# A change to a kernel

A Trainium2 kernel in Tile. Each change is traced through the code before it is run; then its result is given, and at the end why.

## The inputs

From the reference program:

~~~python
D_MODEL = 1024
BATCH = 1
SEQ = 1024
DEPTH = 1
DEC_BATCH = 1
DEC_SEQ = 32
PAST_LEN = 512
CHUNK = 64
N_META = 16
Q_BLOCK = 128
N_GROUPS = 4
GROUP_W = D_MODEL // N_GROUPS
HEAD_DIM = 64
N_HEADS = GROUP_W // HEAD_DIM
LRU_BLOCKS = 4
LRU_BW = GROUP_W // LRU_BLOCKS
LRU_C = 8.0
CONV_W = 4
D_FF = 2816
FFN_CONV = 3
ALPHA = (2.0 * DEPTH) ** 0.25
BETA_INIT = (8.0 * DEPTH) ** -0.25
LN_EPS = 1e-5
RMS_EPS = 1e-6
IN_SPLITS = (GROUP_W, GROUP_W,
             GROUP_W, GROUP_W, GROUP_W, N_HEADS,
             GROUP_W, GROUP_W, GROUP_W,
             GROUP_W, GROUP_W, GROUP_W, N_HEADS, N_HEADS, GROUP_W)
D_IN = 12 * GROUP_W + 3 * N_HEADS
STATE_NAMES = ('lru_conv', 'lru_h', 'fox_k', 'fox_v', 'fox_logf', 'sb_k', 'sb_v', 'dn_conv', 'dn_S', 'ffn_conv')
kernel_name = 'hybrid_streaming_encoder_step'
_first_inputs = setup_inputs
_narrow_inputs = setup_inputs
~~~

The reference program's inputs, by name, type and shape:

~~~text
x_prompt: float32 [1, 1024, 1024]
x_sample: float32 [1, 32, 1024]
state_lru_conv: float32 [1, 1, 3, 256]
state_lru_h: float32 [1, 1, 256]
cache_fox_k: float32 [1, 1, 512, 4, 64]
cache_fox_v: float32 [1, 1, 512, 4, 64]
cache_fox_logf: float32 [1, 1, 512, 4]
cache_sb_k: float32 [1, 1, 512, 4, 64]
cache_sb_v: float32 [1, 1, 512, 4, 64]
state_dn_conv: float32 [1, 1, 3, 768]
state_dn_S: float32 [1, 1, 4, 64, 64]
state_ffn_conv: float32 [1, 1, 2, 2816]
meta_tokens: float32 [16, 1024]
ln_in_g: float32 [1024]
ln_in_b: float32 [1024]
w_in: float32 [1, 1024, 3084]
b_in: float32 [1, 3084]
lru_conv_w: float32 [1, 4, 256]
lru_conv_b: float32 [1, 256]
lru_w_a: float32 [1, 4, 64, 64]
lru_b_a: float32 [1, 256]
lru_w_x: float32 [1, 4, 64, 64]
lru_b_x: float32 [1, 256]
lru_lambda: float32 [1, 256]
dn_conv_w: float32 [1, 4, 768]
dn_a_log: float32 [1, 4]
dn_dt_bias: float32 [1, 4]
dn_norm_g: float32 [1, 64]
grp_norm_g: float32 [1, 3, 256]
w_o: float32 [1, 1024, 1024]
ln1_g: float32 [1, 1024]
ln1_b: float32 [1, 1024]
ffn_w_in: float32 [1, 1024, 5632]
ffn_conv_w: float32 [1, 3, 2816]
ffn_conv_b: float32 [1, 2816]
ffn_w_out: float32 [1, 2816, 1024]
ln2_g: float32 [1, 1024]
ln2_b: float32 [1, 1024]
~~~

## The kernel

This version passes the check below. Parts that the changes do not touch are left out, as marked.

~~~python
# ... lines 1 to 5 stand in the diff
F32 = mybir.dt.float32
F32R = mybir.dt.float32r
I32 = mybir.dt.int32
AF = mybir.ActivationFunctionType
OP = mybir.AluOpType
AX = mybir.AxisListType
P = 128
D = 1024
NS = 32
NM = 16
SEQ = 1024
T = NS + NM + SEQ
# ... lines 18 to 22 left out
ALPHA = 2.0 ** 0.25
LN_EPS = 1e-5
RMS_EPS = 1e-6
NEG = -1e30
UW = 1080
TB = [(0, 48)] + [(48 + 128 * i, 128) for i in range(8)]
# ... lines 29 to 34 left out
def AP(t, offset, ap):
    return bass.AP(tensor=t.tensor, offset=t.offset + offset, ap=ap)
class Gen:
    def __init__(self, tc, ins, outs, ctx):
# ... lines 39 to 44 stand in the diff
        self.wp = tp("wp", 2)
        self.tp = tp("tp", 2)
        self.hp = tp("hp", 1)
        self.pp = tp("pp", 2, space=bass.MemoryType.PSUM)
        self.dp = tp("dp", 1, space=bass.MemoryType.DRAM)
    def nm(self, s):
        self.n += 1
        return f"{s}_{self.n}"
    def C(self, shape, name, dt=F32):
        return self.cp.tile(shape, dt, name=name, tag=name)
    def U(self, name="u", dt=F32, w=UW):
        t = self.up.tile([P, UW], dt, name=self.nm(name), tag="U")
        return t if w == UW else t[:, :w]
    def S(self, shape, tag, bufs=2, dt=F32):
        return self.tp.tile(shape, dt, name=self.nm(tag), tag=tag, bufs=bufs)
    def H(self, name, w=384, dt=F32):
        return self.hp.tile([P, 384], dt, name=self.nm(name), tag="h1", bufs=NH1)[:, :w]
    def S1(self, name, n=256):
        return self.tp.tile([P, 256], F32, name=self.nm(name), tag="s1", bufs=NS1)[:, :n]
    def PS(self, name="ps"):
        return self.pp.tile([P, 512], F32, name=self.nm(name), tag="ps", bufs=2)
# ... lines 66 to 72 stand in the diff
        r = self.nc.scalar.activation(out, in_, f, bias=bias, scale=scale, **k)
        if f in TABLES["all"]:
            assert f in TABLES[self.tab], (f, self.tab)
# ... lines 76 to 81 stand in the diff
                               reason="activation table")
    def table(self, name):
        ld = self.nc.scalar.preload_act_table_set(name).ins
# ... lines 85 to 87 left out
    def tt(self, out, a, b, op, eng=None):
        return (eng or self.nc.vector).tensor_tensor(out, a, b, op)
    def ts(self, out, a, s1, s2, op0, op1=None, eng=None):
        eng = eng or self.nc.vector
        if op1 is None:
            return eng.tensor_scalar(out, a, s1, None, op0)
        return eng.tensor_scalar(out, a, s1, s2, op0, op1)
    def stt(self, out, a, s, b, op0, op1, eng=None):
        return (eng or self.nc.vector).scalar_tensor_tensor(out, a, s, b, op0, op1)
    def mm(self, out, l, r, start, stop):
        return self.nc.tensor.matmul(out, l, r, start=start, stop=stop)
# ... lines 99 to 101 left out
    def rsqrt(self, out, v, tmp, eng=None):
        self.act(tmp, v, AF.Ln)
        self.act(out, tmp, AF.Exp, scale=-0.5)
# ... lines 105 to 113 left out
        for _ in range(3):
# ... lines 115 to 117 left out
    def consts(self):
        nc, I = self.nc, self.I
# ... lines 120 to 145 left out
        self.ones = self.C([P, P], "ones")
# ... lines 147 to 156 left out
        def pack(rows, parts, extra=0):
# ... lines 158 to 165 left out
        ps = self.PS()
# ... lines 167 to 174 left out
        ps = self.PS()
# ... lines 176 to 180 left out
        ps = self.PS()
# ... lines 182 to 207 left out
    def ln_in(self):
        nc, I = self.nc, self.I
        self.hT = [[self.U("hh", F32R, T) for _ in range(8)], [self.U("hl", F32R, T) for _ in range(8)]]
        for ci, (c0, cw) in enumerate(CH):
# ... lines 212 to 222 left out
            for f in range(8):
# ... lines 224 to 230 left out
                hi, lo = self.hT[0][f][:, c0:c0 + cw], self.hT[1][f][:, c0:c0 + cw]
                nc.vector.tensor_copy(hi, hs[:, :cw])
                self.tt(lo, hs[:, :cw], hi.bitcast(F32), OP.subtract, nc.gpsimd)
    def normalise(self, x, n):
        nc = self.nc
        st = self.S([P, 2, 6], "bst", 3)
# ... lines 237 to 243 left out
    def split_w(self, src, ap, n, m):
        nc = self.nc
        w = n * m
        st = self.wp.tile([P, 512], F32, name=self.nm("wst"), tag="wst", bufs=NWS)[:, :w]
        hi = self.wp.tile([P, 512], F32R, name=self.nm("whi"), tag="whi", bufs=NWH)[:, :w]
        lo = self.wp.tile([P, 512], F32R, name=self.nm("wlo"), tag="wlo", bufs=NWH)[:, :w]
        nc.sync.dma_start(st.rearrange("p (k m) -> p k m", k=n), ap)
        self.act(hi, st, AF.Copy)
        self.tt(lo, st, hi.bitcast(F32), OP.subtract, nc.gpsimd)
        return hi, lo
    def load_w(self, src, ld, row, nk, col):
        H, L = [], []
        for k0 in range(0, nk, 4):
            n = min(4, nk - k0)
            hi, lo = self.split_w(src, AP(src, (row + P * k0) * ld + col, [[ld, P], [P * ld, n], [1, P]]), n, P)
            for i in range(n):
# ... lines 260 to 269 stand in the diff
            self.mm(ps[:, :cw], whi[k], xh[k][:, c0:c0 + cw], k == 0, False)
            self.mm(ps[:, :cw], whi[k], xl[k][:, c0:c0 + cw], False, False)
            self.mm(ps[:, :cw], wlo[k], xh[k][:, c0:c0 + cw], False, k == n - 1)
    def proj(self, c, evac):
        whi, wlo = self.load_w(self.I["w_in"], 3084, 0, 8, c)
        for ci, (c0, cw) in enumerate(CH):
            ps = self.MM()
            self.dense_chunk(ps, whi, wlo, self.hT[0], self.hT[1], c0, cw)
            evac(ps, ci, c0, cw)
    def proj_t(self, key):
        nc, I, O = self.nc, self.I, self.O
# ... lines 281 to 297 stand in the diff
        self.vd[key] = dr
        nx = w - 256
        if nx:
            ex = self.ex[key] = self.C([P, 9, nx], "ex" + key)
            nc.vector.memset(ex, 0.0)
        bias = self.H("bias_v", w)
        o = 0
        for c, k in pieces:
            nc.sync.dma_start(bias[:, o:o + k], AP(I["b_in"], c, [[0, P], [1, k]]))
            o += k
        for tb, (t0, n) in enumerate(TB):
            ps = self.MM()
            for k in range(8):
                xh, xl = self.hT[0][k][:, t0:t0 + n], self.hT[1][k][:, t0:t0 + n]
                wh, wl = hi[k // 4][:, k % 4, :], lo[k // 4][:, k % 4, :]
# ... lines 313 to 334 left out
    def evac_pad(self, dst, pad, ps, ci, c0, cw, bias=None, f=AF.Identity):
# ... lines 336 to 343 left out
        ps = self.PS()
# ... lines 345 to 354 left out
        ps = self.PS()
# ... lines 356 to 370 left out
        self.act(e, z, AF.Exp, scale=-1.0)
# ... lines 372 to 400 left out
    def lru(self):
        nc = self.nc
        G3 = [(0, 359), (359, 358), (717, 358)]
        L = LP
        hs, st = [], []
# ... lines 406 to 443 left out
        for f in range(2):
# ... lines 445 to 447 left out
            self.proj(C_LRU_G + P * f, lambda ps, ci, c0, cw: self.act(g[:, c0:c0 + cw], ps[:, :cw], AF.Gelu_apprx_tanh,
                                                                     bias=b))
# ... lines 450 to 453 left out
        ps = self.PS()
        for tb, (t0, n) in enumerate(TB):
# ... lines 456 to 479 left out
        x, e, g, eg, el, hb, be, hb2 = (t[:, i] for i in range(8))
# ... lines 481 to 486 left out
        self.act(e, e, AF.Exp, scale=-1.0)
        self.act(e, e, AF.Ln, bias=1.0)
# ... lines 489 to 497 left out
        ps = self.PS()
# ... lines 499 to 510 left out
        ps = self.PS()
        self.mm(ps[:, 0:72], self.ones, gi, True, True)
        self.dn_G = self.C([P, 9, 2, 2], "dnG")
# ... lines 514 to 518 left out
    def dn_conv(self, idx):
        nc = self.nc
        L = LP
# ... lines 522 to 542 left out
    def cols(self, y, tb):
        if tb == 0:
            return [(y[:, 0:32], 0, 32), (y[:, 35:51], 32, 16)]
        t0 = TB[tb][0] + 3
        return [(y[:, t0:t0 + P], 0, P)]
    def dn_norms(self, ys):
        nc = self.nc
        ps = self.PS()
# ... lines 551 to 566 left out
        self.ts(r[:, :, 0, :], r[:, :, 0, :], 0.125, None, OP.mult)
        self.dn_ri = r
    def dn_begin(self):
        nc = self.nc
        h4 = lambda s: s.rearrange("p (h d) -> p h d", h=4)
        t0 = self.U("dn0", F32, 1024)
        w0 = t0[:, 512:704].rearrange("p (i t) -> p i t", i=4)
        self.KT, self.VB, self.qgT, self.MA = [h4(t0[:48, 0:256])], [h4(t0[:48, 256:512])], [w0[:, 0:2]], [None]
        self.wT0, self.xe0, self.A0 = w0[:, 2:4], h4(t0[:48, 704:896]), h4(t0[:64, 896:1024])
        self.M0 = self.U("dnM0", F32, 1024)[:64].rearrange("p (u t) -> p u t", u=32)
        nc.gpsimd.memset(self.M0, 0.0)
# ... lines 578 to 583 stand in the diff
            self.qgT += self.dn_blocks("qg", (2, P), 256)
        if tb % 2 == 1:
            self.MA += self.dn_blocks("dnMA", (4, 2, 64), 512)
        m, le = (self.m32, 32) if tb == 0 else (self.m64, 64)
        gm, dm = (self.S1(x, 4 * le).rearrange("p (h t) -> p h t", h=4) for x in ("gm", "dm"))
        leb = m[2][:, None, :].to_broadcast([P, 4, le])
        self.tt(gm, self.dn_g[:, tb, :, None].to_broadcast([P, 4, le]), leb, OP.mult, nc.gpsimd)
        ps = self.PS()
        self.mm(ps[:, :4 * le], m[1], gm, True, True)
        self.act(dm, ps[:, :4 * le].rearrange("p (h t) -> p h t", h=4), AF.Exp)
        self.tt(dm, dm, leb, OP.mult, nc.gpsimd)
        pa = self.PW()
# ... lines 596 to 607 left out
        kb, qh, qg = (w[:, i] for i in range(3))
# ... lines 609 to 614 left out
        pt = self.PW()
# ... lines 616 to 622 left out
        self.act(fT[:, 0:4, :n], v[:, 0, :, :n], AF.Copy)
        self.act(fT[:, 4:6, :n], v[:, 1, 0:2, :n], AF.Copy)
        self.act(self.qgT[tb][:, :, :n], v[:, 1, 2:4, :n], AF.Copy)
        pm = self.PW()
        for pr in range(2):
            for e in range(2):
                r = slice(64 * e, 64 * e + 64)
                for c0, cn in self.dn_chunks(tb):
                    o = pm[c0:c0 + cn, e, P * pr:P * pr + P].rearrange("p (m t) -> p m t", m=2)[:, :, :cn]
                    self.mm(o, fT[r, 4 + pr, c0:c0 + cn], fT[r, 2 * pr:2 * pr + 2, c0:c0 + cn], True, True)
        pv = pm.rearrange("p e (a m t) -> p e a m t", a=4, m=2)
        he = lambda a: a.rearrange("p (a e) t -> p e a t", e=2)
        for e in range(2):
# ... lines 636 to 641 stand in the diff
                for mi, dst in ((0, self.M0[q, 0:4]), (1, self.A0[q])):
                    self.tt(he(dst)[:, e, :, :cn], pv[q, e, 0:2, mi, :cn], he(dm)[q, e, :, :cn], OP.mult)
    def dn_substitute(self, mu, np_):
        nc = self.nc
        x = self.U("mx", F32, 1024)[:np_]
# ... lines 647 to 650 left out
        for j in range(31):
            a, b = 31 - j, j + 1
            tv = tmp[:, :a * b].rearrange("p (i c) -> p i c", i=a)
            self.tt(tv, mu[:, j + 1:, j:j + 1].to_broadcast([np_, a, b]),
# ... lines 655 to 657 left out
    def dn_wu(self, tb, e, r64):
# ... lines 659 to 662 left out
        kt, vb = self.KT[tb][:n], self.VB[tb][:n]
        self.tt(ke[:n], kt, bc(self.dn_be), OP.mult, nc.gpsimd)
        self.tt(kt, kt, bc(self.dn_el), OP.mult, nc.gpsimd)
        pu, pw = self.PS(), self.PW()
# ... lines 667 to 678 left out
        else:
            nc.vector.tensor_copy(self.wT[tb].rearrange("p a (c t) -> p c a t", c=2), wv[:, :, 0:2, :])
    def dn_solve0(self):
# ... lines 682 to 685 left out
        xt = self.U("xt", F32, 1024)[:64].rearrange("p (u t) -> p u t", u=32)
        nc.vector.transpose(xt.rearrange("p u t -> p t u"), x)
        e = self.xe0
        nc.gpsimd.memset(e, 0.0)
        for c0, cn in self.dn_chunks(0):
            r = slice(c0, c0 + cn)
            nc.gpsimd.tensor_copy(e[r, :, c0:c0 + cn], xt[r, 0:4, :cn])
# ... lines 693 to 703 stand in the diff
        xt = self.U("xt", F32, 1024).rearrange("p (u t) -> p u t", u=32)
        xn = self.U("xn", F32, 1024).rearrange("p (u t) -> p u t", u=32)
        nc.vector.transpose(xn.rearrange("p u s -> p s u"), x.rearrange("p t s -> p s t"))
        nc.vector.transpose(xt.rearrange("p u t -> p t u"), x)
        self.wT = [self.wT0]
        for i in range(2):
            self.wT += self.dn_blocks("wt", (2, P), 256)
            us = slice(16 * i, 16 * i + 16)
            xe = self.U("xe", F32, 1024).rearrange("p (u t) -> p u t", u=16)
            for g in range(4):
# ... lines 714 to 720 stand in the diff
                ra, rb = slice(64 * c, 64 * c + 32), slice(64 * c + 32, 64 * c + 64)
                for u in range(16):
                    tb, h = 1 + 4 * i + u // 4, u % 4
                    self.mm(py[rb, 32 * u:32 * u + 32], self.MA[tb][ra, h, 0, 32:64], xn[ra, 16 * i + u, :], True, True)
                self.act(y[rb], py[rb], AF.Copy, scale=-1.0)
            for c in range(2):
                ra, rb = slice(64 * c, 64 * c + 32), slice(64 * c + 32, 64 * c + 64)
                for u in range(16):
                    self.mm(px[ra, 32 * u:32 * u + 32], y[rb, 32 * u:32 * u + 32], xt[rb, 16 * i + u, :], True, True)
                nc.vector.tensor_copy(xe[ra, :, 32:64], px[ra].rearrange("p (u t) -> p u t", u=16))
            for b in range(4):
                self.dn_wu(1 + 4 * i + b, lambda r, h: xe[r, 4 * b + h, :], [slice(0, 64), slice(64, 128)])
    def dn_chain(self):
        nc, I = self.nc, self.I
# ... lines 735 to 737 left out
        half = [slice(0, 64), slice(64, 128)]
        S = ring[2]
        for e in range(2):
            nc.sync.dma_start(S[half[e], :, e, :], AP(I["state_dn_S"], 4096 * e, [[64, 64], [8192, 2], [1, 64]]))
        pa, pb = self.PW(), self.PW()
        ws, pos = pa[:, 0], [pa[:, 1], pb[:, 0]]
        pS = ws[:, 256:384].rearrange("p (a d) -> p a d", a=2)
        step = 0
        for tb, (t0, n) in enumerate(TB):
            po = pos[tb % 2]
            for ic, (c0, cn) in enumerate(self.dn_chunks(tb)):
                r = slice(c0, c0 + cn)
                if tb == 0 and ic == 1:
# ... lines 751 to 775 stand in the diff
                    for e in range(2):
                        h = 2 * pr + e
                        a = self.A0[r, h, :cn] if tb == 0 else self.MA[tb][r, h, 1, :]
                        self.mm(po[r, 64 * h:64 * h + 64], a, vb[r, h, :], S is None, S is None or e == 1)
                S = Sn
            self.dn_out(tb, po)
        self.dn_store(S, "p_dn_S")
    def dn_out(self, tb, po):
        nc = self.nc
        t0, n = TB[tb]
# ... lines 786 to 788 left out
        on = self.S1("on")[:n]
# ... lines 790 to 797 left out
        pt = self.PS()
        for pr in range(2):
# ... lines 800 to 807 left out
    def qk_proj(self, key):
        nc, O = self.nc, self.O
        cq, ck = (C_FQ, C_FK) if key == "f" else (C_SQ, C_SK)
        oname = "fox_k" if key == "f" else "sb_k"
        small = self.qS[key] = self.C([P, 2, 2, 32], "smq" + key)
        for pr in range(2):
            for isk in range(2):
                dr = self.dp.tile([2, P, T], F32R, name=f"scr{key}{pr}{isk}", tag=f"scr{key}{pr}{isk}")
                self.qk[key, pr, isk] = dr
                c = (ck if isk else cq) + P * pr
                o8 = (0 if key == "f" else 2) + pr
                bias = self.bin[c] if isk else self.bin8[:, o8:o8 + 1]
                def ev(ps, ci, c0, cw):
                    x = self.H("qx", 384)
                    hi = self.H("qhi", 384, F32R)
                    lo = self.H("qlo", 384, F32R)
                    self.act(x[:, :cw], ps[:, :cw], AF.Identity, bias=bias, scale=1.0 if isk else 0.125)
                    nc.vector.tensor_copy(hi[:, :cw], x[:, :cw])
                    self.tt(lo[:, :cw], x[:, :cw], hi[:, :cw].bitcast(F32), OP.subtract, nc.gpsimd)
                    for i, t in ((0, hi), (1, lo)):
                        nc.sync.dma_start(dr[i, :, c0:c0 + cw].bitcast(F32), t[:, :cw].bitcast(F32))
                    if ci == 0:
                        self.ts(small[:, isk, pr, :], x[:, 0:32], 1.0, None, OP.mult, eng=nc.gpsimd)
                    if not isk:
                        return
                    po = self.PS()
                    ks = self.H("ks", 384).rearrange("p (b d) -> p b d", b=3)
                    o = 0
                    tbs = CHTB[ci]
                    for i, tb in enumerate(tbs):
                        n = TB[tb][1]
                        self.tr(po[:n, P * i:P * i + P], x[:, o:o + n])
                        o += n
                    i0 = 0
                    if ci == 0:
                        nc.scalar.copy(ks[:48, 0, :], po[:48, 0:P])
                        i0 = 1
                        nc.scalar.dma_start(AP(O["s_" + oname], P * pr, [[256, NS], [1, P]]), ks[:NS, 0, :])
                        nc.scalar.dma_start(AP(O["p_" + oname], P * pr, [[256, NM], [1, P]]), ks[NS:48, 0, :])
                    nc.scalar.copy(ks[:, i0:, :], po[:, P * i0:3 * P].rearrange("p (b d) -> p b d", d=P))
                    r0 = NM + P * (tbs[i0] - 1)
                    nc.scalar.dma_start(AP(O["p_" + oname], r0 * 256 + P * pr, [[256, P], [P * 256, 3 - i0], [1, P]]),
                                        ks[:, i0:, :])
                self.proj(c, ev)
    def fox_logf(self):
        nc, I, O = self.nc, self.I, self.O
# ... lines 854 to 858 left out
        self.act(e, e, AF.Exp, scale=-1.0)
        self.act(e, e, AF.Ln, bias=1.0)
# ... lines 861 to 869 left out
        nf = self.U("nf")
# ... lines 871 to 883 left out
        self.nfd = self.dp.tile([4, T], F32, name="nfd", tag="nfd")
# ... lines 885 to 906 left out
        for key, op in (("f", OP.is_gt), ("s", OP.is_ge)):
# ... lines 908 to 910 left out
    def load_v(self, key):
# ... lines 912 to 914 left out
        vs, vm = (v0[:r, 260 * i:260 * i + 260].rearrange("p (h d) -> p h d", h=4)[:, :, :vw] for i, r in ((0, 32), (1, 16)))
        vt = [self.U("v" + key, F32, 4 * 4 * vw).rearrange("p (b h d) -> p b h d", b=4, h=4) for _ in range(2)]
# ... lines 917 to 926 left out
    def stacked(self, key, h):
        nc = self.nc
        pr, h2 = divmod(h, 2)
        r = slice(64 * h2, 64 * h2 + 64)
        q = self.U("qst", F32R, T)
        kh = self.U("kst", F32R, T)
        kl = self.U("klt", F32R, T)
        dq, dk = self.qk[key, pr, 0], self.qk[key, pr, 1]
        b = lambda a: a.bitcast(F32)
        for half in range(2):
            o = slice(64 * half, 64 * half + 64)
            nc.sync.dma_start(b(q[o, 32:T]), b(dq[half, r, 32:T]))
            nc.sync.dma_start(b(kh[o, 32:T]), b(dk[0, r, 32:T]))
            nc.sync.dma_start(b(kl[o, 32:T]), b(dk[1, r, 32:T]))
        return q, kh, kl
# ... lines 942 to 951 stand in the diff
            e = min(s + 512, w)
            d0, d1 = max(s, q0 - k0), min(e, q0 - k0 + n)
            diag = b == j and d0 < d1
            self.mm(z[:n, s:e], q[:, q0:q0 + n], kh[:, k0 + s:k0 + e], True, False)
# ... lines 956 to 962 stand in the diff
        vs, vm, vt, _ = V
        x = self.PS()
        o = x[32:48, 256:256 + vw] if j == 0 else x[:, 256:256 + vw]
# ... lines 966 to 976 stand in the diff
            if key == "f":
# ... lines 978 to 986 stand in the diff
            rc = rc[32:48] if j == 0 else rc
            nc.vector.reciprocal(rc, o[:, 64:65])
            self.ts(dst, o[:, 0:64], rc, None, OP.mult)
        else:
            nc.vector.tensor_copy(dst, o)
    def attn(self, key):
        nc = self.nc
        V = self.load_v(key)
# ... lines 995 to 1009 stand in the diff
        for kb in range(a, b + 1):
            w = 16 if kb == 0 else P
# ... lines 1012 to 1050 stand in the diff
        vw = 65 if key == "f" else 64
        kc = self.U("kc", F32, 1024).rearrange("p (b d) -> p b d", b=4)
        nc.scalar.dma_start(kc, I[kn].rearrange("a b (n p) h d -> p (a b n) (h d)", p=P))
# ... lines 1054 to 1056 left out
        for b in range(4):
            nc.scalar.dma_start(vc[:, b, :, 0:64], I[vn].rearrange("a b (n p) h d -> (a b n) p h d", p=P)[b])
        kT = self.U("kTp", F32, 1024).rearrange("p (a k) -> p a k", a=2)
        for pr in range(2):
            ps = self.PS()
# ... lines 1062 to 1064 left out
        z = self.PW().rearrange("p b c -> p (b c)")
        sm = self.qS[key]
        for h in range(4):
            pr, h2 = divmod(h, 2)
            r = slice(64 * h2, 64 * h2 + 64)
            o = slice(32 * h, 32 * h + 32)
# ... lines 1071 to 1073 left out
            self.mm(z[:, 0:512], self.selh, self.nfs[:, 0:512], False, True)
            self.mm(z[:, 512:544], self.selh, self.nfs[:, 512:544], False, False)
        self.mm(z[:, 512:544], self.ident, self.msk[key], False, True)
# ... lines 1077 to 1087 stand in the diff
        pt = self.U("pt", F32, 512).rearrange("p (b n) -> p b n", b=4)
        nc.scalar.copy(pt, ps.rearrange("p (b n) -> p b n", b=4))
        x = self.PS()
        self.tr(x[:32, :P], p[:, 512:544])
        pn = self.S([32, P], "pn", 1)
        nc.vector.tensor_copy(pn, x[:32, :P])
        po = self.PS()
        for h in range(4):
            o = po[0:32, vw * h:vw * h + vw]
            for b in range(4):
                self.mm(o, pt[:, b, 32 * h:32 * h + 32], vc[:, b, h, :], b == 0, False)
            self.mm(o, pn[:, 32 * h:32 * h + 32], vs[:, h, :], False, True)
        src = po[0:32, 0:4 * vw].rearrange("p (h d) -> p h d", h=4)
# ... lines 1101 to 1107 left out
    def attn_out(self, key, ot):
# ... lines 1109 to 1112 left out
        for tb, (t0, n) in enumerate(TB):
            self.act(sq[:n], ot[tb][:n], AF.Square, accum_out=v[:n, tb:tb + 1])
        self.rms_done(v, r)
        for tbs in ([0], [1, 2, 3, 4], [5, 6, 7, 8]):
            t0 = TB[tbs[0]][0]
# ... lines 1118 to 1126 left out
    def residual(self):
        self.h = [self.U("h", F32, D) for _ in range(9)]
        for tb, (t0, n) in enumerate(TB):
            for half in range(2):
                ps = self.PS()
                for i in range(4):
                    for j in range(2):
                        self.mm(ps[:n, P * i:P * i + P], self.hT[j][4 * half + i][:, t0:t0 + n], self.identr, j == 0, j == 1)
                self.act(self.h[tb][:n, 512 * half:512 * half + 512], ps[:n], AF.Copy, scale=ALPHA)
    def w_o(self, k0, i):
        nc = self.nc
        xh, xl = [], []
        for k in (k0, k0 + 1):
            x = self.U("cat", F32, T)
            nc.sync.dma_start(x, self.catd[k])
            hi, lo = self.U("ch", F32R, T), self.U("cl", F32R, T)
            self.act(hi, x, AF.Copy)
            self.tt(lo, x, hi.bitcast(F32), OP.subtract, nc.gpsimd)
# ... lines 1145 to 1151 stand in the diff
                    a, b = xh[k][:, t0:t0 + n], xl[k][:, t0:t0 + n]
                    self.mm(ps[:n], a, wh[k], k == 0, False)
                    self.mm(ps[:n], b, wh[k], False, False)
                    self.mm(ps[:n], a, wl[k], False, k == 1)
                h = self.h[tb][:n, 512 * half:512 * half + 512]
                if i is None:
                    self.tt(h, h, ps[:n], OP.add)
                else:
                    self.stt(h, ps[:n], self.rms_r[i][:n, tb:tb + 1], h, OP.mult, OP.add)
# ... lines 1161 to 1171 left out
    def ln1(self):
# ... lines 1173 to 1175 left out
        for ci, (c0, cw) in enumerate(CH):
            for tb in CHTB[ci]:
                self.layer_norm(self.h[tb], TB[tb][1], gains)
            for f in range(8):
# ... lines 1180 to 1185 left out
                hi, lo = self.x1[0][f][:, c0:c0 + cw], self.x1[1][f][:, c0:c0 + cw]
                self.act(hi, ps[:, :cw], AF.Copy)
                self.tt(lo, ps[:, :cw], hi.bitcast(F32), OP.subtract)
    def ffn_tile(self, f):
        nc, I = self.nc, self.I
        L = 1074
# ... lines 1192 to 1194 left out
        whi, wlo = self.load_w(I["ffn_w_in"], 2 * DFF, 0, 8, P * f)
        for ci, (c0, cw) in enumerate(CH):
# ... lines 1197 to 1208 left out
        whi, wlo = self.load_w(I["ffn_w_in"], 2 * DFF, 0, 8, DFF + P * f)
        hi, lo = self.U("ah", F32R, T), self.U("al", F32R, T)
        for ci, (c0, cw) in enumerate(CH):
            ps = self.MM()
            self.dense_chunk(ps, whi, wlo, self.x1[0], self.x1[1], c0, cw)
            a = y[:, c0:c0 + cw]
            if ci == 0:
                self.tt(a[:, 0:NS], g[:, 0:NS], ps[:, 0:NS], OP.mult)
                self.tt(a[:, NS:cw], g[:, NS + 2:cw + 2], ps[:, NS:cw], OP.mult)
            else:
                self.tt(a, g[:, c0 + 2:c0 + cw + 2], ps[:, :cw], OP.mult)
# ... lines 1220 to 1266 stand in the diff
                self.tr(ps[:48, P * i:P * i + P], self.acc0[:, 48 * (4 * half + i):48 * (4 * half + i) + 48])
            h = self.h[0][:48, 512 * half:512 * half + 512]
# ... lines 1269 to 1276 stand in the diff
        f = 0
        for g, n in enumerate(FFN_GROUPS):
            acts = []
            f0 = f
            for i in range(n):
                acts.append(self.ffn_tile(f))
                f += 1
            if f < NFT:
                self.ffn_out(f0, acts, g == 0)
            else:
                self.ffn_last(f0, acts)
    def ln2(self, tb, gains):
# ... lines 1289 to 1291 left out
        if tb == 0:
            nc.sync.dma_start(AP(O["y_sample"], 0, [[D, NS], [1, D]]), y[:NS])
        else:
            nc.sync.dma_start(AP(O["y_prompt"], (tb - 1) * P * D, [[D, P], [1, D]]), y)
    def build(self):
        self.catd = self.dp.tile([8, P, T], F32, name="catd", tag="catd")
# ... lines 1298 to 1300 left out
        self.consts()
        self.lru_params()
        self.table(T_GELU)
# ... lines 1304 to 1312 stand in the diff
        self.dn_norms(ys)
        self.dn_begin()
        for tb in range(9):
            self.dn_pre(tb, ys)
            if tb == 0:
                self.dn_solve0()
# ... lines 1319 to 1334 stand in the diff
NU, NH1, NS1, NWS, NWH = 35, 6, 6, 3, 4
LP = 1075
FFN_GROUPS = [4, 4, 4, 4, 4, 2]
TABLES = {"natural_log_exp_and_others": (AF.Exp, AF.Ln), "gelu_apprx_tanh_and_others": (AF.Tanh, AF.Gelu_apprx_tanh),
          "sqrt_and_others": (AF.Sqrt,), "all": (AF.Exp, AF.Ln, AF.Tanh, AF.Gelu_apprx_tanh, AF.Sqrt)}
T_EXP, T_GELU, T_SQRT = "natural_log_exp_and_others", "gelu_apprx_tanh_and_others", "sqrt_and_others"
_INS = ['x_prompt', 'x_sample', 'state_lru_conv', 'state_lru_h', 'cache_fox_k', 'cache_fox_v', 'cache_fox_logf',
        'cache_sb_k', 'cache_sb_v', 'state_dn_conv', 'state_dn_S', 'state_ffn_conv', 'meta_tokens', 'ln_in_g', 'ln_in_b',
        'w_in', 'b_in', 'lru_conv_w', 'lru_conv_b', 'lru_w_a', 'lru_b_a', 'lru_w_x', 'lru_b_x', 'lru_lambda', 'dn_conv_w',
        'dn_a_log', 'dn_dt_bias', 'dn_norm_g', 'grp_norm_g', 'w_o', 'ln1_g', 'ln1_b', 'ffn_w_in', 'ffn_conv_w',
        'ffn_conv_b', 'ffn_w_out', 'ln2_g', 'ln2_b']
def _state(pre, L):
# ... lines 1347 to 1368 left out
~~~

## The check

Each version is built for the chip and then run in the instruction-level simulator with its race detector on. The run must end, and the outputs must be finite and agree with the reference within bounds. A version can fail by a data race, a semaphore race, a deadlock, NaN or inf, wrong values, a read of memory that it has not written, or a refusal by the build. The simulator fills memory that was never written with NaN and refuses most reads of bytes that still belong to an earlier tile. Tile gives a tile its slot at its first write; tiles of one tag take their slots in the order in which the code first writes them, while other ready work may be reordered; a deadlock over slots is found when the kernel is built. The race detector takes semaphore waits and drains, with what follows from them, as order. Queue order serves between TensorE's matmuls and transposes, except in the row-tile case below; on another engine it does not order a compute instruction's write after an earlier compute instruction's read, whatever the distance. It also counts as data races, when nothing orders them, two engines on one PSUM bank and 32-partition quadrant, reads included; two matmuls from different row tiles of one tiling mode into one bank and quadrant; and two Pool instructions in which different Q7 cores both read or both write the same 16 partitions, the cores being counted from each operand's start partition. A wait on an engine's compute instruction covers its earlier compute instructions. Most reads of SBUF or PSUM bytes last written under another tensor's name are refused, padding included.

## Change 1, to the kernel above

~~~diff
--- before.py
+++ after.py
@@ -1,5 +1,5 @@
 import math
-from contextlib import ExitStack
+from contextlib import ExitStack, contextmanager
 import concourse.bass as bass
 import concourse.tile as tile
 from concourse import mybir
@@ -39,6 +39,7 @@
         self.tc, self.nc, self.I, self.O, self.ctx = tc, tc.nc, ins, outs, ctx
         self.n = 0
         self.tab_users = []
+        self.mmi, self.wide = 0, True
         tp = lambda name, bufs, **k: ctx.enter_context(tc.tile_pool(name=name, bufs=bufs, **k))
         self.cp = tp("cp", 1)
         self.up = tp("up", NU)
@@ -66,7 +67,13 @@
     def PW(self, name="pw"):
         return self.pp.tile([P, 2, 512], F32, name=self.nm(name), tag="pw", bufs=2)
     def MM(self, name="mm"):
-        return self.pp.tile([P, 512], F32, name=self.nm(name), tag="mm", bufs=2)
+        i = self.mmi = (self.mmi + 1) % 6
+        if not self.wide or i < 2:
+            self.mmi %= 2
+            return self.pp.tile([P, 512], F32, name=self.nm(name), tag="mm", bufs=2)
+        if i % 2 == 0:
+            self.mmp = self.PW()
+        return self.mmp[:, i % 2]
     def act(self, out, in_, f, bias=0.0, scale=1.0, **k):
         if f == AF.Copy:
             return self.nc.scalar.activation(out, in_, f, scale=scale, **k)
@@ -76,6 +83,12 @@
             self.order(r.ins, self.tab_load)
             self.tab_users.append(r.ins)
         return r
+    @contextmanager
+    def first(self):
+        p = self.tc.cur_priority
+        self.tc.cur_priority = p - 100000
+        yield
+        self.tc.cur_priority = p + (self.tc.cur_priority - (p - 100000))
     def order(self, later, earlier):
         self.tc.add_manual_dep(later, earlier.name,
                                mybir.DependencyInfo(mybir.DependencyClass.NoSync, mybir.DependencyReason.DATA),
@@ -260,10 +273,16 @@
                 H.append(hi[:, P * i:P * i + P])
                 L.append(lo[:, P * i:P * i + P])
         return H, L
-    def load_rows(self, src, row, nk, half):
-        r = [self.split_w(src, AP(src, (row + P * k) * D + 512 * half, [[D, P], [P * D, 1], [1, 512]]), 1, 512)
-             for k in range(nk)]
-        return [a for a, _ in r], [b for _, b in r]
+    def load_rows(self, src, row, nk, c0, w):
+        H, L = [], []
+        g = 512 // w
+        for k0 in range(0, nk, g):
+            n = min(g, nk - k0)
+            hi, lo = self.split_w(src, AP(src, (row + P * k0) * D + c0, [[D, P], [P * D, n], [1, w]]), n, w)
+            for i in range(n):
+                H.append(hi[:, w * i:w * i + w])
+                L.append(lo[:, w * i:w * i + w])
+        return H, L
     def dense_chunk(self, ps, whi, wlo, xh, xl, c0, cw):
         n = len(xh)
         for k in range(n):
@@ -281,17 +300,21 @@
         pieces = {"s": ((C_SV, 256), (C_DAB, 8)), "f": ((C_FV, 260),), "g": ((C_DG, 256),)}[key]
         w = sum(x[1] for x in pieces)
         hi, lo = [], []
+        g = 512 // w
         for half in range(2):
-            st = self.U("wvs", F32, 4 * w).rearrange("p (k m) -> p k m", k=4)
-            o = 0
-            for c, k in pieces:
-                nc.sync.dma_start(st[:, :, o:o + k], AP(I["w_in"], half * 512 * 3084 + c,
-                                                       [[3084, P], [P * 3084, 4], [1, k]]))
-                o += k
             h = self.U("wvh", F32R, 4 * w).rearrange("p (k m) -> p k m", k=4)
             l = self.U("wvl", F32R, 4 * w).rearrange("p (k m) -> p k m", k=4)
-            self.act(h, st, AF.Copy)
-            self.tt(l, st, h.bitcast(F32), OP.subtract, nc.gpsimd)
+            for k0 in range(0, 4, g):
+                st = self.wp.tile([P, 512], F32, name=self.nm("wst"), tag="wst", bufs=NWS)[:, :g * w]
+                st = st.rearrange("p (k m) -> p k m", k=g)
+                o = 0
+                for c, k in pieces:
+                    nc.sync.dma_start(st[:, :, o:o + k], AP(I["w_in"], (half * 512 + k0 * P) * 3084 + c,
+                                                           [[3084, P], [P * 3084, g], [1, k]]))
+                    o += k
+                hk, lk = h[:, k0:k0 + g, :], l[:, k0:k0 + g, :]
+                self.act(hk, st, AF.Copy)
+                self.tt(lk, st, hk.bitcast(F32), OP.subtract, nc.gpsimd)
             hi.append(h)
             lo.append(l)
         dr = self.dp.tile([9, P, 256], F32, name="vd" + key, tag="vd" + key)
@@ -578,6 +601,8 @@
     def dn_pre(self, tb, ys):
         nc = self.nc
         n = TB[tb][1]
+        if tb == 1:
+            self.md = self.U("md", F32, 1024).rearrange("p (u t) -> p u t", u=32)
         if tb % 4 == 1:
             self.KT += self.dn_blocks("kt", (4, 64), 256)
             self.VB += self.dn_blocks("vb", (4, 64), 256)
@@ -636,6 +661,11 @@
             if tb:
                 o = self.MA[tb].rearrange("p (a e) m t -> p e a m t", e=2)[:, e]
                 self.tt(o, pv[:, e, 0:2], he(dm)[:, e, :, None, :].to_broadcast([P, 2, 2, 64]), OP.mult)
+                if e:
+                    for g in range(4):
+                        r, c = slice(32 * g, 32 * g + 32), 32 * (g % 2)
+                        self.ts(self.md[r, 4 * tb - 4:4 * tb], self.MA[tb][r, :, 0, c:c + 32], 1.0, None, OP.mult,
+                                eng=nc.gpsimd)
                 continue
             for c0, cn in self.dn_chunks(0):
                 q = slice(c0, c0 + cn)
@@ -693,11 +723,7 @@
         self.dn_wu(0, lambda r, h: e[r, h, :], [slice(0, 48)])
     def dn_solve(self):
         nc = self.nc
-        md = self.U("md", F32, 1024).rearrange("p (u t) -> p u t", u=32)
-        for tb in range(1, 9):
-            for g in range(4):
-                r, c = slice(32 * g, 32 * g + 32), 32 * (g % 2)
-                self.ts(md[r, 4 * tb - 4:4 * tb], self.MA[tb][r, :, 0, c:c + 32], 1.0, None, OP.mult, eng=nc.gpsimd)
+        md = self.md
         mu = self.U("mu", F32, 1024).rearrange("p (t s) -> p t s", t=32)
         nc.vector.transpose(mu, md.rearrange("p u t -> p t u"))
         x = self.dn_substitute(mu, P)
@@ -714,7 +740,7 @@
                 r, c = slice(32 * g, 32 * g + 32), 32 * (g % 2)
                 if g % 2:
                     nc.gpsimd.memset(xe[r, :, 0:32], 0.0)
-                self.ts(xe[r, :, c:c + 32], xt[r, us, :], 1.0, None, OP.mult, eng=nc.gpsimd)
+                self.act(xe[r, :, c:c + 32], xt[r, us, :], AF.Copy)
             py, px = self.PS(), self.PS()
             y = self.U("dny", F32, 512)
             for c in range(2):
@@ -751,25 +777,26 @@
                     self.dn_store(S, "s_dn_S")
                     S = None
                 vb = self.VB[tb]
-                if S is not None:
-                    sg = self.S([P, 2, 64], "dnSg", 2)
-                    for e in range(2):
-                        self.tt(sg[half[e]], S[half[e], :, e, :],
-                                self.dn_G[half[e], tb, ic, :, None].to_broadcast([64, 2, 64]), OP.mult, nc.gpsimd)
-                    for pr in range(2):
-                        self.mm(ws[r, P * pr:P * pr + P], self.wT[tb][:, pr, r], S[:, pr], True, True)
-                    vv = vb[r].rearrange("p h d -> p (h d)")
-                    self.tt(vv, vv, ws[r, 0:256], OP.subtract)
-                for h in range(4):
-                    pr, e = divmod(h, 2)
-                    self.mm(pS[half[e], pr, :], self.KT[tb][r, h, :], vb[r, h, :], True, True)
                 Sn = ring[step % 3]
                 step += 1
-                for e in range(2):
+                with self.first():
                     if S is not None:
-                        self.tt(Sn[half[e], :, e, :], pS[half[e]], sg[half[e]], OP.add)
-                    else:
-                        nc.vector.tensor_copy(Sn[half[e], :, e, :], pS[half[e]])
+                        sg = self.S([P, 2, 64], "dnSg", 2)
+                        for e in range(2):
+                            self.tt(sg[half[e]], S[half[e], :, e, :],
+                                    self.dn_G[half[e], tb, ic, :, None].to_broadcast([64, 2, 64]), OP.mult, nc.gpsimd)
+                        for pr in range(2):
+                            self.mm(ws[r, P * pr:P * pr + P], self.wT[tb][:, pr, r], S[:, pr], True, True)
+                        vv = vb[r].rearrange("p h d -> p (h d)")
+                        self.tt(vv, vv, ws[r, 0:256], OP.subtract)
+                    for h in range(4):
+                        pr, e = divmod(h, 2)
+                        self.mm(pS[half[e], pr, :], self.KT[tb][r, h, :], vb[r, h, :], True, True)
+                    for e in range(2):
+                        if S is not None:
+                            self.tt(Sn[half[e], :, e, :], pS[half[e]], sg[half[e]], OP.add)
+                        else:
+                            nc.vector.tensor_copy(Sn[half[e], :, e, :], pS[half[e]])
                 for pr in range(2):
                     if S is not None:
                         self.mm(po[r, P * pr:P * pr + P], self.qgT[tb][:, pr, r], S[:, pr], True, False)
@@ -942,10 +969,10 @@
     def attn_chunks(self, j):
         runs = [(0, j)] if j < 8 else [(0, 1), (2, 8)]
         return [(a, b, 32 if a == 0 else 48 + P * (a - 1), 48 + P * b) for a, b in runs]
-    def scores(self, st, key, j, b, k0, k1):
+    def scores(self, st, key, n, j, b, k0, k1):
         q, kh, kl = st
         z = self.PW().rearrange("p b c -> p (b c)")
-        q0, n = (32, 16) if j == 0 else (TB[j][0], P)
+        q0 = 32 if j == 0 else TB[j][0]
         w = k1 - k0
         m = self.mneg_r if key == "f" else self.mnegs_r
         for s in range(0, w, 512):
@@ -956,7 +983,7 @@
             self.mm(z[:n, s:e], q[:, q0:q0 + n], kl[:, k0 + s:k0 + e], False, not diag)
             if diag:
                 self.mm(z[:n, d0:d1], self.identr[:n, :n], m[:n, d0 - (q0 - k0):d1 - (q0 - k0)], False, True)
-        return z[:n, :w], n
+        return z[:n, :w]
     def attn_row(self, key, h, j, blocks, n, V, ot):
         nc = self.nc
         vw = 65 if key == "f" else 64
@@ -966,11 +993,10 @@
         self.tr(x[:16, 0:n], blocks[0])
         t0 = self.S([16, P], "pt0", 2)
         nc.vector.tensor_copy(t0[:, :n], x[:16, :n])
-        self.mm(o, t0[:, :n], vm[:, h, :], True, j == 0)
         pt = self.U("pt", F32, 1024).rearrange("p (b n) -> p b n", b=8) if j else None
         for a in range(1, j + 1, 4):
             g = min(4, j + 1 - a)
-            ps = self.PS()
+            ps = self.MM()
             for i in range(g):
                 self.tr(ps[:, P * i:P * i + P], blocks[a + i])
             dst, src = pt[:, a - 1:a - 1 + g, :], ps[:, :P * g].rearrange("p (g n) -> p g n", n=P)
@@ -978,9 +1004,9 @@
                 self.act(dst, src, AF.Copy)
             else:
                 nc.vector.tensor_copy(dst, src)
-            for i in range(g):
-                kb = a + i
-                self.mm(o, pt[:, kb - 1, :], vt[(kb - 1) // 4][:, (kb - 1) % 4, h, :], False, kb == j)
+        self.mm(o, t0[:, :n], vm[:, h, :], True, j == 0)
+        for kb in range(1, j + 1):
+            self.mm(o, pt[:, kb - 1, :], vt[(kb - 1) // 4][:, (kb - 1) % 4, h, :], False, kb == j)
         dst = ot[j][32:48 if j == 0 else P, 64 * h:64 * h + 64] if j == 0 else ot[j][:, 64 * h:64 * h + 64]
         if key == "f":
             rc = self.S([P, 1], "rc", 2)
@@ -995,15 +1021,28 @@
         ot = [V[3]] + [u[:, b] for u in (self.U("ot", F32, 1024).rearrange("p (b d) -> p b d", b=4) for _ in range(2))
                      for b in range(4)]
         self.sample_attn(key, V[0], ot[0])
-        for h in range(4):
-            st = self.stacked(key, h)
-            nf = None
-            if key == "f":
-                nf = self.U("nfb", F32, T)
-                nc.scalar.dma_start(nf[:, 32:T], AP(self.nfd, h * T + 32, [[0, P], [1, T - 32]]))
-            for j in range(9):
-                blocks, n = self.fox_row(st, nf, j) if key == "f" else self.sb_row(st, j)
-                self.attn_row(key, h, j, blocks, n, V, ot)
+        runs = [(h, j, c) for h in range(4) for j in range(9) for c in reversed(self.attn_chunks(j))]
+        stages = self.fox_stages if key == "f" else self.sb_stages
+        rows = {}
+        for t in range(len(runs) + len(stages)):
+            for s in range(len(stages) + 1):
+                if not 0 <= t - s < len(runs):
+                    continue
+                h, j, c = runs[t - s]
+                if s == 0 and j == 0:
+                    st = self.stacked(key, h)
+                    nf = None
+                    if key == "f":
+                        nf = self.U("nfb", F32, T)
+                        nc.scalar.dma_start(nf[:, 32:T], AP(self.nfd, h * T + 32, [[0, P], [1, T - 32]]))
+                d = rows.setdefault((h, j), {})
+                if not d:
+                    d.update(st=st, nf=nf, j=j, n=16 if j == 0 else P, blocks={}, carry=0.0)
+                if s < len(stages):
+                    stages[s](d, *c)
+                elif c[0] == 0:
+                    del rows[h, j]
+                    self.attn_row(key, h, j, d["blocks"], d["n"], V, ot)
         self.attn_out(key, ot)
     def row_blocks(self, a, b, p):
         out, o = {}, 0
@@ -1012,39 +1051,51 @@
             out[kb] = p[:, o:o + w]
             o += w
         return out
-    def fox_row(self, st, nf, j):
-        nc = self.nc
-        s = self.U("s", F32, T)
-        mx = self.S([P, 3], "mx", 3)
-        ch = self.attn_chunks(j)
-        for i, (a, b, k0, k1) in enumerate(ch):
-            z, n = self.scores(st, "f", j, b, k0, k1)
-            nc.vector.tensor_tensor_reduce(s[:n, k0 - 32:k1 - 32], z, nf[:n, k0:k1], 1.0, 2 * NEG, OP.add, OP.max,
-                                           mx[:n, i:i + 1])
-        nc.vector.tensor_reduce(mx[:n, 2:3], mx[:n, 0:len(ch)], AX.X, OP.max, negate=True)
-        p = s[:n, 0:k1 - 32]
-        self.act(p, p, AF.Exp, bias=mx[:n, 2:3])
-        return self.row_blocks(0, j, p), n
-    def sb_chunk(self, z, n, w, carry):
-        nc = self.nc
+    @property
+    def fox_stages(self):
+        return [self.fox_max, self.fox_exp]
+    @property
+    def sb_stages(self):
+        return [self.sb_log, self.sb_sum]
+    def fox_max(self, d, a, b, k0, k1):
+        nc, n, j = self.nc, d["n"], d["j"]
+        if b == j:
+            d["s"], d["mx"] = self.U("s", F32, T), self.S([P, 3], "mx", 4)
+        s, mx = d["s"], d["mx"]
+        z = self.scores(d["st"], "f", n, j, b, k0, k1)
+        i = 0 if b == j else 1
+        nc.vector.tensor_tensor_reduce(s[:n, k0 - 32:k1 - 32], z, d["nf"][:n, k0:k1], 1.0, 2 * NEG, OP.add, OP.max,
+                                       mx[:n, i:i + 1])
+        if a == 0:
+            nc.vector.tensor_reduce(mx[:n, 2:3], mx[:n, 0:i + 1], AX.X, OP.max, negate=True)
+    def fox_exp(self, d, a, b, k0, k1):
+        if a:
+            return
+        n, j = d["n"], d["j"]
+        p = d["s"][:n, 0:16 + P * j]
+        self.act(p, p, AF.Exp, bias=d["mx"][:n, 2:3])
+        d["blocks"] = self.row_blocks(0, j, p)
+    def softplus_log(self, z, n, w):
         e = self.U("sbe", F32, w)[:n]
-        c = self.U("sbc", F32, w)[:n]
         self.act(e, z, AF.Abs)
         self.act(e, e, AF.Exp, scale=-1.0)
         self.act(e, e, AF.Ln, bias=1.0)
+        return e
+    def sb_probs(self, z, e, n, w, carry):
+        c = self.U("sbc", F32, w)[:n]
         self.stt(e, z, 0.0, e, OP.max, OP.add)
-        nc.vector.tensor_tensor_scan(c[:, ::-1], self.ones[:n, 0:1].to_broadcast([n, w]), e[:, ::-1], carry,
-                                     OP.mult, OP.add)
+        self.nc.vector.tensor_tensor_scan(c[:, ::-1], self.ones[:n, 0:1].to_broadcast([n, w]), e[:, ::-1], carry,
+                                          OP.mult, OP.add)
         self.tt(e, z, c, OP.subtract)
         self.act(e, e, AF.Exp)
-        return e, c[:, 0:1]
-    def sb_row(self, st, j):
-        carry, blocks = 0.0, {}
-        for a, b, k0, k1 in reversed(self.attn_chunks(j)):
-            z, n = self.scores(st, "s", j, b, k0, k1)
-            p, carry = self.sb_chunk(z, n, k1 - k0, carry)
-            blocks.update(self.row_blocks(a, b, p))
-        return blocks, n
+        return c[:, 0:1]
+    def sb_log(self, d, a, b, k0, k1):
+        z = self.scores(d["st"], "s", d["n"], d["j"], b, k0, k1)
+        d[a] = z, self.softplus_log(z, d["n"], k1 - k0)
+    def sb_sum(self, d, a, b, k0, k1):
+        z, e = d[a]
+        d["carry"] = self.sb_probs(z, e, d["n"], k1 - k0, d["carry"])
+        d["blocks"].update(self.row_blocks(a, b, e))
     def sample_attn(self, key, vs, o0):
         nc, I = self.nc, self.I
         kn, vn = ("cache_fox_k", "cache_fox_v") if key == "f" else ("cache_sb_k", "cache_sb_v")
@@ -1077,11 +1128,12 @@
         z = z[:, 0:544]
         if key == "f":
             p = self.U("psm", F32, 544)
-            mx = self.S([P, 3], "mx", 3)
+            mx = self.S([P, 3], "mx", 4)
             nc.vector.tensor_reduce(mx[:, 0:1], z, AX.X, OP.max, negate=True)
             self.act(p, z, AF.Exp, bias=mx[:, 0:1])
         else:
-            p, _ = self.sb_chunk(z, P, 544, 0.0)
+            p = self.softplus_log(z, P, 544)
+            self.sb_probs(z, p, P, 544, 0.0)
         ps = self.PS()
         for b in range(4):
             self.tr(ps[:, P * b:P * b + P], p[:, P * b:P * b + P])
@@ -1145,7 +1197,7 @@
             xh.append(hi)
             xl.append(lo)
         for half in range(2):
-            wh, wl = self.load_rows(self.I["w_o"], P * k0, 2, half)
+            wh, wl = self.load_rows(self.I["w_o"], P * k0, 2, 512 * half, 512)
             for tb, (t0, n) in enumerate(TB):
                 ps = self.MM()
                 for k in range(2):
@@ -1220,47 +1272,48 @@
             self.act(hi[:, c0:c0 + cw], a, AF.Copy)
             self.tt(lo[:, c0:c0 + cw], a, hi[:, c0:c0 + cw].bitcast(F32), OP.subtract, nc.gpsimd)
         return hi, lo
-    def ffn_acc(self, tb, half, wh, wl, acts, first):
+    def ffn_acc(self, tb, c0, wh, wl, acts, first):
         t0, n = TB[tb]
         m = len(acts)
-        ps = self.MM()
+        ps = self.MM()[:n, :256]
         for k, (xh, xl) in enumerate(acts):
             a, b = xh[:, t0:t0 + n], xl[:, t0:t0 + n]
-            self.mm(ps[:n], a, wh[k], k == 0, False)
-            self.mm(ps[:n], b, wh[k], False, False)
-            self.mm(ps[:n], a, wl[k], False, k == m - 1)
-        h = self.h[tb][:n, 512 * half:512 * half + 512]
+            self.mm(ps, a, wh[k], k == 0, False)
+            self.mm(ps, b, wh[k], False, False)
+            self.mm(ps, a, wl[k], False, k == m - 1)
+        h = self.h[tb][:n, c0:c0 + 256]
         if first:
-            self.stt(h, h, ALPHA, ps[:n], OP.mult, OP.add)
+            self.stt(h, h, ALPHA, ps, OP.mult, OP.add)
         else:
-            self.tt(h, h, ps[:n], OP.add)
-    def ffn_acc0(self, half, wh, wl, acts, first):
+            self.tt(h, h, ps, OP.add)
+    def ffn_acc0(self, c0, wh, wl, acts, first):
         m = len(acts)
         ps = self.MM()
-        for i in range(4):
+        for i in range(2):
             o = ps[:, 48 * i:48 * i + 48]
             c = slice(P * i, P * i + P)
             for k, (xh, xl) in enumerate(acts):
                 self.mm(o, wh[k][:, c], xh[:, 0:48], k == 0, False)
                 self.mm(o, wh[k][:, c], xl[:, 0:48], False, False)
                 self.mm(o, wl[k][:, c], xh[:, 0:48], False, k == m - 1)
-        a = self.acc0[:, 192 * half:192 * half + 192]
+        a = self.acc0[:, 3 * c0 // 8:3 * c0 // 8 + 96]
         if first:
-            self.nc.vector.tensor_copy(a, ps[:, :192])
+            self.nc.vector.tensor_copy(a, ps[:, :96])
         else:
-            self.tt(a, a, ps[:, :192], OP.add)
+            self.tt(a, a, ps[:, :96], OP.add)
     def ffn_out(self, f0, acts, first):
-        for half in range(2):
-            wh, wl = self.load_rows(self.I["ffn_w_out"], P * f0, len(acts), half)
-            self.ffn_acc0(half, wh, wl, acts, first)
+        for c0 in range(0, D, 256):
+            wh, wl = self.load_rows(self.I["ffn_w_out"], P * f0, len(acts), c0, 256)
+            self.ffn_acc0(c0, wh, wl, acts, first)
             for tb in range(1, 9):
-                self.ffn_acc(tb, half, wh, wl, acts, first)
+                self.ffn_acc(tb, c0, wh, wl, acts, first)
     def ffn_last(self, f0, acts):
-        w = [self.load_rows(self.I["ffn_w_out"], P * f0, len(acts), half) for half in range(2)]
+        quarters = range(0, D, 256)
+        w = [self.load_rows(self.I["ffn_w_out"], P * f0, len(acts), c0, 256) for c0 in quarters]
         self.store_states2()
         gains = self.gain_tiles("ln2")
-        for half in range(2):
-            self.ffn_acc0(half, *w[half], acts, False)
+        for c0 in quarters:
+            self.ffn_acc0(c0, *w[c0 // 256], acts, False)
         for half in range(2):
             ps = self.PS()
             for i in range(4):
@@ -1269,8 +1322,8 @@
             self.stt(h, h, ALPHA, ps[:48], OP.mult, OP.add)
         self.ln2(0, gains)
         for tb in range(1, 9):
-            for half in range(2):
-                self.ffn_acc(tb, half, *w[half], acts, False)
+            for c0 in quarters:
+                self.ffn_acc(tb, c0, *w[c0 // 256], acts, False)
             self.ln2(tb, gains)
     def ffn(self):
         self.acc0 = self.H("acc0")
@@ -1304,9 +1357,11 @@
         self.ln_in()
         self.lru()
         self.proj_t("g")
+        self.proj_t("s")
+        self.proj_t("f")
         ys = [[self.dn_conv(2 * i + pr) for pr in range(2)] for i in range(3)]
         self.store_states1()
-        self.proj_t("s")
+        self.wide = False
         self.table(T_EXP)
         self.attn_consts()
         self.dn_gates()
@@ -1319,16 +1374,16 @@
         self.dn_solve()
         self.dn_chain()
         self.qk_proj("s")
+        self.qk_proj("f")
+        self.fox_logf()
+        self.residual()
         self.attn("s")
-        self.proj_t("f")
-        self.fox_logf()
-        self.qk_proj("f")
-        self.residual()
-        self.attn("f")
         self.w_o(0, 0)
         self.w_o(6, None)
+        self.attn("f")
         self.w_o(4, 2)
         self.w_o(2, 1)
+        self.wide = True
         self.ln1()
         self.table(T_GELU)
         self.ffn()
~~~

### Trace

1. Hunks in diff order.
 - Import, `self.mmi`/`self.wide`: host state only.
 - `MM`: cycles over the two `mm` tiles and the halves of two `pw` tiles.
 - `first`: shifts `tc.cur_priority`.
 - `load_rows`: several rows of width w in one `wst`/`whi`/`wlo` tile.
 - `proj_t`: staging goes from tag U to `wst`.
 - `dn_pre`/`dn_solve`: `md` is a U tile filled from tb 1 on.
 - `xe` copy: Pool to ScalarE.
 - `dn_chain`: state update inside `first()`.
 - `scores`, `attn_row`, `attn`, fox/sb stages: software pipeline; transposes go to `MM`; `mx` bufs 3 to 4.
 - `ffn_*`: quarters of 256 columns.
 - `build`: `proj_t`, `fox_logf`, `qk_proj`, `w_o` reordered; `wide` toggled.

2. PSUM budget. `ps` 2 banks, `mm` 2, `pw` 2×2 = 4: 8 banks, unchanged. First `MM()` call: i = 1, an `mm` tile. i = 2: new `PW`, half 0. i = 3: half 1. i = 4: new `PW`. i = 5: half 1. i = 0: `mm`. Half 1 never precedes its `PW()`, because i = 3 or 5 follows i = 2 or 4. Setting `wide` False reduces `mmi` to 0 or 1, and on the return to True the next i is 1 or 2. Each half is its own 2 KiB bank, so a `start` in one half leaves the other's bits alone and no bank is shared by PE and the evacuating engine.

3. Can a half-used pair jam the `pw` slots? `CHTB` has three chunks (tb lists starting at 0, groups to 8) and each `proj` makes three calls, each `proj_t` nine. From i = 1 the triples are 1,2,3 and 4,5,0, so no pair straddles a projection. In `ffn_out` pairs may straddle quarters, but no other `PW` stands in the printed lines there, and the second half's write needs no new slot. During `dn_chain`, where `pa` and `pb` hold both `pw` slots, `self.wide = False` keeps `qk_proj` on `mm`. Closed on that line.

4. `load_rows`. w = 512: g = 1, as before. w = 256, four rows: g = 2, two tiles of 2×256 = 512 columns. The slices `hi[:, w * i:w * i + w]` are 256 wide. In `ffn_last`, two acts: one hi and one lo per quarter, four of each held, and NWH is 4. No later split is printed before their use. Closed.

5. `proj_t`. "s": w = 264, g = 1; "f": 260, g = 1; "g": 256, g = 2, 512 columns. k0 covers 0..3 and the source offset is `(half * 512 + k0 * P) * 3084 + c`. All four k slices of h and l are written before the matmul reads them.

6. `ffn_acc0`. c0 = 0, 256, 512, 768 gives acc0 offsets 0, 96, 192, 288, each 96 wide, ending at 384. The transposes read `48 * (4 * half + i)`; column block 2 (c0 = 256, i = 0) sits at 96 = 48·2. It matches. `ffn_acc` output is [n, 256] against h columns c0..c0+256. Right.

7. `md`. Is it completely written? tb 1..8 write columns 4tb-4..4tb, four quadrants each, after e = 1 when both head parities of MA are stored: 32 columns of 32, all partitions. Both operands are in SBUF with equal start partitions, so Pool is allowed. The matching transpose reads it after tb 8.

8. U slots with `md` held longer. At tb 7–8 in program order: hT 16, ys 6, dn0 1, KT 2, VB 2, qg 2, MA 4, md 1 = 34. M0 is last used by the tb 0 solve. One slot of 35 is left for temporaries. The allocations of `w` and `fT` are left out; if both are U, `w` ends with the transposes into `pt`, before the first copy into fT, so one slot suffices. This is tight, and the gates' pool is also not printed; no cycle follows from what is printed.

9. `xe`. ScalarE Copy of [32, 16, 32] at starts 0, 32, 64, 96, SBUF to SBUF. Pool's memset covers other columns, and Tile orders the overlaps. `AF.Copy` bypasses the table check. Fine.

10. `dn_chain`. `Sn = ring[step % 3]` now precedes the block; step 0 has S = ring[2], Sn = ring[0], as before. Order among ws, vv, pS, Sn is data-driven. Can po matmuls now slip behind later chain steps harmfully? They read S and vb; a ring tile is rewritten three steps on, after those reads by Tile's WAR dependence. ws and pS share bank `pa[:,0]`, po uses `pa[:,1]` or `pb[:,0]`. pS row tiles 0 (ic 0) and 64 (ic 1; 32 at tb 0) meet one bank, but between them lies the DVE read of pS, so semaphores order them. Could the raised priority let `pa` grab a `pw` slot before dn_pre's tiles? Tiles of one tag are first written in code order, which closes it. `dnSg` has its own tag.

11. Attention pipeline, fox. j = 0: run (0,0), 32..48, w 16, n 16. j = 3: (0,3), 32..432, p width 16+384 = 400. j = 8: reversed gives (2,8) first, k 176..1072, b == j, allocates s and mx, column 0; then (0,1), 32..176, i = 1, and the reduce covers columns 0:2. `fox_exp` returns for a = 2 and then covers 1040 columns, all written. attn_row runs only when c[0] == 0, after the row's last stage; `del rows[h, j]` comes after every other use. t runs to len(runs)+len(stages)-1, so the last row drains.

12. Stick-breaking. z(t) is written at stage 0 while z(t-1) is read later in the same t. z(t) takes the slot of z(t-2), last read by `sb_sum` at t-1. Two `pw` slots suffice since `wide` is False. The carry of (2,8) is a live `sbc` tile read one trip later. Each VectorE op has at most one PSUM input (z).

13. U count in attn("f"): h 9, V 3, ot 2, two heads' q/kh/kl 6, nfb 2, about four s, pt 1: about 27. mx: at most three live, four buffers. "s": similar. No jam.

14. `attn_row`. x's transpose and its copy precede the first write of o; now the whole o group, start on t0 and stop at kb == j, is consecutive after the transposes. For j = 0 the loop is empty and stop is True. Transposes in `mm` bring no other start into o's bank.

15. Build order. `residual` precedes attn("s"), and h exists before `w_o(0, 0)`. hT's last readers (`qk_proj`, `residual`) all precede. catd 0–1 and 6–7 come from lru and dn_out; 4–5 and 2–3 are read after both attentions. `fox_logf` follows `proj_t("f")`, which writes ex. The tables stay T_EXP through attention, and the printed projection part of proj_t uses only Copy.

16. Weighing. No printed line gives a wrong index, unwritten read or bank clash. The riskiest new access is `md` in the full U pool at tb 7–8, closed at 35 of 35 by w's end before fT; after it, the hoisted chain, closed by the ring's dependences and tag order. The forecast is a pass, with a remaining chance of a slot deadlock through left-out allocations.

Verdict before the run: it passes the check (chance of passing: 77 in 100).

### Result

The version passed the check.

## Why change 1 passed

A near version deadlocked:

~~~text
DeadlockException: Deadlock detected!
Tile whi_1070_7029 (needed by I-7032, InstActivation from kernel.py::79) is waiting for a slot of tag 'whi' of pool 'wp' (bufs=4); all of that tag's slots are held by whi_1034_6849, whi_1037_6855, whi_1049_6933, whi_1052_6939.
Tile wst_1087_7118 (needed by I-7121, InstDMACopy from kernel.py::263) is waiting for a slot of tag 'wst' of pool 'wp' (bufs=3); all of that tag's slots are held by wst_1069_7028, wst_1072_7034, wst_1084_7112.
Tile pw_780_5751 (needed by I-5752, InstMatmult from kernel.py::111) is waiting for a slot of tag 'pw' of pool 'pp' (bufs=2); all of that tag's slots are held by pw_770_5705, pw_778_5741.
[cut]
~~~

From that version to this one (the hunks that bear on the fault; 3 others are left out):

~~~diff
--- before.py
+++ after.py
@@ -1022,12 +1022,12 @@
                      for b in range(4)]
         self.sample_attn(key, V[0], ot[0])
-        rows = [(h, j) for h in range(4) for j in range(9)]
+        runs = [(h, j, c) for h in range(4) for j in range(9) for c in reversed(self.attn_chunks(j))]
         stages = self.fox_stages if key == "f" else self.sb_stages
-        live = {}
-        for t in range(len(rows) + len(stages)):
+        rows = {}
+        for t in range(len(runs) + len(stages)):
             for s in range(len(stages) + 1):
-                if not 0 <= t - s < len(rows):
+                if not 0 <= t - s < len(runs):
                     continue
-                h, j = rows[t - s]
+                h, j, c = runs[t - s]
                 if s == 0 and j == 0:
                     st = self.stacked(key, h)
@@ -1036,11 +1036,11 @@
                         nf = self.U("nfb", F32, T)
                         nc.scalar.dma_start(nf[:, 32:T], AP(self.nfd, h * T + 32, [[0, P], [1, T - 32]]))
+                d = rows.setdefault((h, j), {})
+                if not d:
+                    d.update(st=st, nf=nf, j=j, n=16 if j == 0 else P, blocks={}, carry=0.0)
                 if s < len(stages):
-                    d = live.setdefault(t - s, {})
-                    if s == 0:
-                        d.update(st=st, nf=nf, j=j, n=16 if j == 0 else P)
-                    stages[s](d)
-                else:
-                    d = live.pop(t - s)
+                    stages[s](d, *c)
+                elif c[0] == 0:
+                    del rows[h, j]
                     self.attn_row(key, h, j, d["blocks"], d["n"], V, ot)
         self.attn_out(key, ot)
@@ -1087,14 +1090,11 @@
         self.act(e, e, AF.Exp)
         return c[:, 0:1]
-    def sb_log(self, d):
-        d["z"] = []
-        for a, b, k0, k1 in reversed(self.attn_chunks(d["j"])):
-            z, n = self.scores(d["st"], "s", d["j"], b, k0, k1)
-            d["z"].append((z, self.softplus_log(z, n, k1 - k0), k1 - k0, a, b))
-    def sb_sum(self, d):
-        carry, d["blocks"] = 0.0, {}
-        for z, e, w, a, b in d["z"]:
-            carry = self.sb_probs(z, e, d["n"], w, carry)
-            d["blocks"].update(self.row_blocks(a, b, e))
+    def sb_log(self, d, a, b, k0, k1):
+        z = self.scores(d["st"], "s", d["n"], d["j"], b, k0, k1)
+        d[a] = z, self.softplus_log(z, d["n"], k1 - k0)
+    def sb_sum(self, d, a, b, k0, k1):
+        z, e = d[a]
+        d["carry"] = self.sb_probs(z, e, d["n"], k1 - k0, d["carry"])
+        d["blocks"].update(self.row_blocks(a, b, e))
     def sample_attn(self, key, vs, o0):
         nc, I = self.nc, self.I
~~~

The rule, from the task's account of Tile: tiles of one tag are first written in code order, and tag `pw` has `bufs=2`.

The tight place is `attn("s")`, where `z` stays in a `pw` slot from `sb_log` to `sb_sum`. In the near version one `sb_log(d)` took every chunk of a row. At j = 8 that is two `PW()` tiles, while row 7's `z` was still waiting for its `sb_sum`, emitted later: three tiles, two slots.

The names fit: `pw_770` is row 7, 771 and 772 its `sbe` and row 6's `sbc`, 773 to 777 row 5's `attn_row` (x, `pt0`, `pt`, two `MM`), `pw_778` row 8's first chunk, 779 its `sbe`, and `pw_780` the refused one. The cycle likely closes through tag U: row 7's `sbc` must follow the second chunk's `sbe`, which needs `pw_780`. The `whi` and `wst` waits are likely consequences.

This version pipelines `runs`, one chunk per trip, and `d["carry"]` links the chunks. So `z(t)` reuses the slot of `z(t-2)`, whose last reader, `sb_sum` at t-1, was already emitted. The near version gave no program, so nothing reached a chip.

The trace in hindsight. Step 12 decided it: it counts two live `z` tiles and names the reader that frees each slot. The closing step ranks `md` in the U pool as riskiest, though the near run broke in `pw`.

One side remark is wrong. Step 11: "`del rows[h, j]` comes after every other use"; the `attn_row` call reading `d["blocks"]` stands after it, harmlessly, since `d` is a local reference. Step 3's "no pair straddles a projection" holds only for a phase that begins at i = 1: by step 2, i can be 2 when `wide` is set again, and then the triples of `ffn_tile` are 2,3,4 and 5,0,1, with one pair across two projections. That is harmless for the reason step 3 gives for `ffn_out`: the second half needs no new slot.

Step 8's 34 of 35 adds up, but rests on left-out lines (the tiles of `ys`, `w`, `fT`). Step 10 leans on the unprinted `ring`. The pass settles the first at the build and the second in the simulator; on a chip, not run.

To carry over. When a Tile loop is software-pipelined, count per trip the tiles a stage takes of each tag plus those whose last reader is emitted later, at the trip with most chunks (here j = 8), against `bufs`.
